# A change to a kernel

A Trainium2 kernel in Tile for eight cores. Each change is traced through the code before it is run; then its result is given, and at the end why.

## The inputs

From the reference program:

~~~python
D_MODEL = 1024
BATCH = 1
SEQ = 512
DEPTH = 1
D_RNN = 1024
RNN_BLOCKS = 4
RNN_BW = D_RNN // RNN_BLOCKS
CONV_W = 4
LRU_C = 8.0
ATT_GROUPS = ((128, 1), (512, 4), (2048, 16))
N_GROUPS = len(ATT_GROUPS)
ATT_HEADS = 8
ATT_HEAD_DIM = 64
ATT_W = ATT_HEADS * ATT_HEAD_DIM
ATT_BLOCK = 128
OFF_XR = 0
OFF_YR = OFF_XR + D_RNN
OFF_Q = OFF_YR + D_RNN
OFF_K = OFF_Q + N_GROUPS * ATT_W
OFF_V = OFF_K + N_GROUPS * ATT_W
OFF_GA = OFF_V + N_GROUPS * ATT_W
OFF_GB = OFF_GA + D_MODEL
N_IN = OFF_GB + D_MODEL
N_EXPERTS = 32
TOP_K = 4
D_FF = D_MODEL
SWIGLU_ALPHA = 1.702
SWIGLU_LIMIT = 7.0
MOE_BLOCK = 128
PLE_DIM = 256
ALPHA = (2.0 * DEPTH) ** 0.25
BETA = (8.0 * DEPTH) ** -0.25
LN_EPS = 1e-5
kernel_name = 'hybrid_rglru_dilated_attn_moe_deepnorm'
_first_inputs = setup_float32
_narrow_inputs = setup_float32
~~~

## The kernel

This version passes the check below. Parts that the changes do not touch are left out, as marked.

~~~python
from contextlib import ExitStack
import numpy as np
import ml_dtypes
import concourse.bass as bass
from concourse import mybir
BF = mybir.dt.bfloat16
I32 = mybir.dt.int32
F32 = mybir.dt.float32
ACT = mybir.ActivationFunctionType
ALU = mybir.AluOpType
AX = mybir.AxisListType
ALPHA = 2.0 ** 0.25
EPS = 1e-5
GROUPS = [list(range(8))]
NEG = -1.0e30
OFF_YR, OFF_Q, OFF_K, OFF_V, OFF_GA, OFF_GB = 1024, 2048, 3584, 5120, 6656, 7680
WBUFS = 16
INFLIGHT = 4
NWARM = 10
CAP = 128
ALL = ("core_a", "core_b", "hbm")
def input_shard_spec():
# ... lines 23 to 37 left out
def _constants():
# ... lines 39 to 43 left out
    cols["iota"] = np.tile(i[None, :], (128, 1))
# ... lines 45 to 53 left out
def kernel(tc, ins, outs):
# ... lines 55 to 62 left out
    with ExitStack() as es:
        cp = es.enter_context(tc.tile_pool(name="cp", bufs=1))
        wp = es.enter_context(tc.tile_pool(name="wp", bufs=WBUFS))
        ex = es.enter_context(tc.tile_pool(name="ex", bufs=1))
        mix = tc.tile_pool(name="mix", bufs=1)
        mx = mix.__enter__()
        ps = tc.tile_pool(name="ps", bufs=4, space=bass.MemoryType.PSUM)
        pp = ps.__enter__()
        def c(name):
            o, n = offs[name]
            return consts[:, o:o + n]
        def f2k(name):
            return mx.tile([128, 512], F32, name=name, tag="f2k", bufs=6)
        def mmt():
            return pp.tile([128, 512], F32, name="mm")
        def tpt():
            return pp.tile([128, 1024], BF, name="tp", tag="mm")
        consts = cp.tile([128, pos], BF, name="consts")
        ident = consts[:, 0:128]
        xs = [mx.tile([128, 1024], BF, name=f"xs{r}", tag="f2k", bufs=6) for r in range(4)]
        x_v = ins["x"][0].rearrange("(i r) d -> i r d", r=4)
        w_in = ins["w_in"][0]
        def load_cols(dst, off, n, eng):
            eng.dma_start(out=dst, in_=w_in[:, bass.ds(off, n)].rearrange("(k p) c -> p k c", p=128))
        vrow = ex.tile([128, 128], BF, name="vrow")
        warm = mx.tile([128, 512], BF, name="warm", tag="f2k", bufs=6)
        nc.vector.memset(warm[:], 0.0)
        vrow2 = mx.tile([128, 128], BF, name="vrow2")
# ... lines 91 to 101 left out
        wxr = mx.tile([128, 8, 256], BF, name="wxr")
        wq01 = mx.tile([128, 8, 128], BF, name="wq01", tag="wz", bufs=3)
        wk01 = mx.tile([128, 8, 128], BF, name="wk01", tag="wz", bufs=3)
        wyr = mx.tile([128, 8, 128], BF, name="wyr", tag="wz", bufs=3)
        wqk2 = mx.tile([128, 8, 128], BF, name="wqk2")
        wv = mx.tile([128, 8, 192], BF, name="wv")
        wga = mx.tile([128, 8, 128], BF, name="wga")
        wgb = mx.tile([128, 8, 128], BF, name="wgb")
        wrg = mx.tile([128, 2, 128], BF, name="wrg")
        wig = mx.tile([128, 2, 128], BF, name="wig")
# ... lines 112 to 129 left out
        def piece(dst, src):
            d = nc.sync.dma_start(out=dst, in_=src)
            if len(flight) >= INFLIGHT:
                tc.add_manual_dep(d.ins, flight[-INFLIGHT].ins.name,
                                  mybir.DependencyInfo(mybir.DependencyClass.Sync, mybir.DependencyReason.DATA),
                                  reason="bulk loads in flight")
            flight.append(d)
        def half(src, q):
            w = wp.tile([128, 8, 512], BF, name="w")
            v = src[:, q * 512:(q + 1) * 512].rearrange("(k p) n -> p k n", p=128)
            for k in range(0, 8, 2):
                piece(w[:, k:k + 2, :], v[:, k:k + 2, :])
            return w
        def big(src):
            return [half(src, q) for q in range(2)]
        def cols_of(w, k, j):
            return w[j // 4][:, k, (j % 4) * 128:(j % 4 + 1) * 128]
        w_rnn = big(ins["w_rnn_out"][0])
        w_att = wp.tile([128, 4, 1024], BF, name="w")
# ... lines 149 to 151 left out
        xr = mx.tile([128, 2, 515], BF, name="xr")
        k0 = mx.tile([128, 512], BF, name="k0")
        k1 = mx.tile([128, 512], BF, name="k1")
# ... lines 155 to 157 left out
        m0 = mx.tile([128, 4, 512], BF, name="m0")
        m1 = mx.tile([128, 128], BF, name="m1")
        nc.gpsimd.memset(m0[:], 0.0)
        nc.gpsimd.memset(m1[:], 0.0)
        fill = nc.gpsimd.to_reg(NEG)
        for r in range(4):
            mv_ = m0[:, r, :].rearrange("p (r j) -> p r j", r=4)
            nc.gpsimd.affine_select(mv_, mv_, [[-1, 4], [-4, 128]], ALU.is_ge, fill, base=r, channel_multiplier=4)
            nc.gpsimd.affine_select(mv_, mv_, [[1, 4], [4, 128]], ALU.is_ge, fill, base=128 - r, channel_multiplier=-4)
        nc.gpsimd.affine_select(m1[:], m1[:], [[-1, 128]], ALU.is_ge, fill, base=0, channel_multiplier=1)
        def own_tokens(dst, src, eng):
            for q in range(2):
                eng.dma_start(out=dst[q * 64:(q + 1) * 64, :], in_=src[:, q * 512:(q + 1) * 512])
        x_own = mx.tile([128, 512], BF, name="x_own")
        own_tokens(x_own, ins["x"][0, bass.ds(pid * 64, 64), :], nc.gpsimd)
        def vec_rows(pool, nm):
            tl = pool.tile([128, 512], BF, name=nm)
            own_tokens(tl, ins[nm][:, :].to_broadcast([64, 1024]), nc.gpsimd)
            return tl
        ln1 = (vec_rows(mx, "ln1_g"), vec_rows(mx, "ln1_b"))
        wr = ex.tile([128, 8, 32], BF, name="wr")
        nc.gpsimd.dma_start(out=wr[:], in_=ins["w_router"][0].rearrange("(k p) e -> p k e", p=128))
        br = ex.tile([1, 32], BF, name="br")
        nc.gpsimd.dma_start(out=br[:], in_=ins["b_router"][:, :])
        mhalf = ex.tile([128, 1], F32, name="mhalf")
        nc.vector.memset(mhalf[:], -0.5)
        quarter = mx.tile([128, 1], F32, name="quarter")
        nc.vector.memset(quarter[:], 0.25)
        ew = [[], [], [], []]
        def load_gate_up(e):
            g_, u_ = ins["w_gate"][0, e], ins["w_up"][0, e]
            g0, u0 = half(g_, 0), half(u_, 0)
            ew[e] += [[g0, half(g_, 1)], [u0, half(u_, 1)]]
        load_gate_up(0)
        load_gate_up(1)
        ew[0].append(big(ins["w_down"][0, 0]))
        vec = mx.tile([128, 13], F32, name="vec")
        sm = mx.tile([128, 8], F32, name="sm")
        diag = mx.tile([128, 8, 128], BF, name="diag")
        xT = mx.tile([128, 8, 512], BF, name="xT")
        xc = mx.tile([128, 2, 512], BF, name="xc")
        qA = mx.tile([128, 512], BF, name="qA")
        qC = mx.tile([64, 512], BF, name="qC")
        k2 = mx.tile([64, 512], BF, name="k2")
        vv = mx.tile([128, 4, 192], BF, name="vv")
        sg = mx.tile([128, 2, 512], BF, name="sg")
        hp = mx.tile([128, 512], BF, name="hp")
        oT = mx.tile([64, 512], BF, name="oT")
        oT_v = oT[:].rearrange("p (i r) -> p r i", r=4)
        def dil(tl, r):
            return tl.rearrange("p (i r) -> p r i", r=4)[:, r, :]
        def zmm(out, wt):
            for k in range(8):
                nc.tensor.matmul(out, lhsT=wt[:, k, :], rhs=xT[:, k, :], start=(k == 0), stop=(k == 7))
        front = tc.manual_schedule(engines={mybir.EngineType.PE, mybir.EngineType.Pool})
        front.__enter__()
        pw = mmt()
        for i in range(NWARM):
            nc.tensor.matmul(pw[:], lhsT=warm[:, 0:128], rhs=warm[:], start=True, stop=True)
        for r in range(4):
            tp = tpt()
# ... lines 219 to 257 left out
        def scores(r):
            s = sc[r] = pp.tile([128, 1024], F32, name="s", bufs=2)
# ... lines 260 to 265 left out
            st = mx.tile([128, 4], F32, name="st", bufs=2)
            nc.vector.tensor_reduce(st[:, 0:1], s[:, 0:768], AX.X, ALU.max)
            nc.vector.tensor_scalar(st[:, 1:2], st[:, 0:1], -0.125, None, ALU.mult)
            pe = mx.tile([128, 768], BF, name="pe", tag="wz", bufs=3)
# ... lines 270 to 273 left out
        def probs_T(r):
            tp = tpt()
            for j in range(6):
                nc.tensor.transpose(tp[:, j * 128:(j + 1) * 128], sc[r][:, j * 128:(j + 1) * 128], ident)
            pt = mx.tile([128, 768], BF, name="pt", tag="wz", bufs=3)
            nc.scalar.copy(pt[:], tp[:, 0:768])
            sc[r] = pt
        def attend(r):
            po = mmt()
            for j in range(6):
                lv = vv[:, j, 0:64] if j < 4 else vv[:, r, (j - 3) * 64:(j - 2) * 64]
                nc.tensor.matmul(po[0:64, 0:128], lhsT=lv, rhs=sc[r][:, j * 128:(j + 1) * 128], start=(j == 0), stop=(j == 5))
            nc.vector.tensor_copy(oT_v[:, r, :], po[0:64, 0:128])
        def merge_gate(i, w):
            pz = mmt()
            zmm(pz[:], w)
            nc.scalar.activation(sg[:, i, :], pz[:], ACT.Tanh, scale=0.5)
            nc.vector.tensor_scalar(sg[:, i, :], sg[:, i, :], 0.5, 0.5, ALU.mult, ALU.add)
        def heat(t, n):
            for i in range(n):
                nc.tensor.matmul(t[:, 0:512], lhsT=ident, rhs=consts[:, 0:512], start=True, stop=True)
# ... lines 295 to 339 left out
        nc.vector.scalar_tensor_tensor(y2[:], y2[:], 1.0, yr[:], ALU.add, ALU.mult)
        nc.vector.scalar_tensor_tensor(hp[:], y2[:], 0.5, hh[:], ALU.mult, ALU.mult)
        merge_gate(1, wgb)
        attend(2)
        probs_T(3)
        ht = pp.tile([128, 1024], F32, name="s", bufs=2)
        heat(ht, 3)
        attend(3)
        g_all = mx.tile([128, 2, 8, 64], BF, name="g_all")
        h_all = mx.tile([128, 8, 64], BF, name="h_all")
        o_all = mx.tile([128, 4, 64], BF, name="o_all")
        with tc.collective(replica_groups=GROUPS, shared_outs=[g_all[:], h_all[:], o_all[:]], sems=4) as cc:
            a2a = "R p (S t) -> S p R t"
            i2 = cc.remote_dma_broadcast_einops(h_all[:], hp[:], remote_sem=cc.sems[2], rearrange=a2a)
            i0 = cc.remote_dma_broadcast_einops(g_all[:, 0], sg[:, 0, :], remote_sem=cc.sems[0], rearrange=a2a)
            i1 = cc.remote_dma_broadcast_einops(g_all[:, 1], sg[:, 1, :], remote_sem=cc.sems[1], rearrange=a2a)
            i3 = cc.remote_dma_broadcast_einops(o_all[:], oT[:], remote_sem=cc.sems[3],
                                                rearrange="R (b a) (S t) -> S (R a) b t", sizes={"a": 16})
            cc.wait_inc(cc.sems[0], i0, acquire=[g_all[:, 0]])
            cc.wait_inc(cc.sems[1], i1, acquire=[g_all[:, 1]])
            cc.wait_inc(cc.sems[2], i2, acquire=[h_all[:]])
            cc.wait_inc(cc.sems[3], i3, acquire=[o_all[:]])
        ya = mmt()
        for j in range(8):
            for k in range(8):
                nc.tensor.matmul(ya[:, j * 64:(j + 1) * 64], lhsT=cols_of(w_rnn, k, j), rhs=h_all[:, k, :],
                                 start=(k == 0), stop=(k == 7))
        t1 = f2k("t1")
        t2 = f2k("t2")
        nc.vector.tensor_mul(t1[:], ya[:], g_all[:, 0].rearrange("p r t -> p (r t)"))
        heat(ht, 10)
        yb = mmt()
        for j in range(8):
            for k in range(4):
                nc.tensor.matmul(yb[:, j * 64:(j + 1) * 64], lhsT=w_att[:, k, j * 128:(j + 1) * 128], rhs=o_all[:, k, :],
                                 start=(k == 0), stop=(k == 3))
        heat(ht, 5)
        mg = mx.tile([128, 8, 64], BF, name="mg")
        for h in range(2):
# ... lines 379 to 381 left out
        pair = ex.tile([128, 128], F32, name="pair")
        nc.vector.tensor_copy(pair[:], c("pair"))
        def by_halves(out, lhs_of, w, n=8, first=True):
            for k in range(n):
                for q in range(2):
                    nc.tensor.matmul(out[q * 64:(q + 1) * 64, :], lhsT=lhs_of(k), rhs=w(k, q),
                                     start=(first and k == 0), stop=(k == n - 1))
        def layer_norm(pool, pq, res, gb, outs_):
            bs = ex.tile([128, 6], F32, name="bs", bufs=2)
            nc.vector.bn_stats(bs[:], res[:])
            mv = ex.tile([128, 8], F32, name="mv", bufs=2)
            nc.vector.bn_aggr(mv[:, 0:2], bs[:])
            nc.vector.tensor_scalar(mv[:, 1:2], mv[:, 1:2], EPS, None, ALU.add)
            nc.tensor.matmul(pq[:, 0:2], lhsT=pair[:], rhs=mv[:, 0:2], start=True, stop=True)
            nc.vector.tensor_copy(mv[:, 2:4], pq[:, 0:2])
            nc.vector.tensor_sub(mv[:, 4:5], mv[:, 0:1], mv[:, 2:3])
            nc.vector.scalar_tensor_tensor(mv[:, 5:6], mv[:, 4:5], mv[:, 4:5], mv[:, 3:4], ALU.mult, ALU.add)
            nc.gpsimd.tensor_tensor(mv[:, 6:7], mv[:, 5:6], mhalf[:], ALU.pow)
            nc.vector.scalar_tensor_tensor(res[:], res[:], mv[:, 2:3], gb[0][:], ALU.subtract, ALU.mult)
            for o in outs_:
                nc.vector.scalar_tensor_tensor(o[:], res[:], mv[:, 6:7], gb[1][:], ALU.mult, ALU.add)
        r1 = ex.tile([128, 512], F32, name="res", bufs=2)
        ph = mmt()
        by_halves(ph, lambda k: mg[:, k, :], lambda k, q: w_out[q][:, k, :])
        nc.vector.scalar_tensor_tensor(r1[:], x_own[:], ALPHA, ph[:], ALU.mult, ALU.add)
        x1 = ex.tile([128, 512], F32, name="x1")
        x1h = ex.tile([128, 512], BF, name="x1h")
        layer_norm(pp, mmt(), r1, ln1, [x1h, x1])
        ps.__exit__(None, None, None)
        mix.__exit__(None, None, None)
        mo = es.enter_context(tc.tile_pool(name="mo", bufs=1, reuse_waits="tile"))
        ps2 = tc.tile_pool(name="ps2", bufs=4, space=bass.MemoryType.PSUM, reuse_waits="tile")
        pp = ps2.__enter__()
        banks = [pp.tile([128, 512], F32, name=f"mm{i}", tag=f"mm{i}", bufs=1) for i in range(4)]
        turn = [0]
        def mm2():
            turn[0] += 1
            return banks[turn[0] % 4]
        def tp2():
            return pp.tile([128, 1024], BF, name="tp", bufs=2)
        for z in banks:
            nc.scalar.mul(z[:], consts[:, 0:512], 0.0)
        x_all = mo.tile([128, 8, 512], BF, name="x_all", tag="land")
        x1l = mo.tile([128, 512], BF, name="x1l")
        nc.vector.tensor_sub(x1l[:], x1[:], x1h[:])
        G = mo.tile([64, 32], BF, name="G")
        G_all = mo.tile([128, 4, 32], BF, name="G_all")
        ccx = tc.collective(replica_groups=GROUPS, shared_outs=[x_all[:], G_all[:]], sems=2)
        cc = ccx.__enter__()
        ix = cc.remote_dma_broadcast_einops(x_all[:], x1h[:], remote_sem=cc.sems[0],
                                            repeat="R (c a) f -> S (R a) c f", sizes={"a": 16})
        xhT = mo.tile([128, 2, 512], BF, name="xhT")
        for i, xx in enumerate((x1h, x1l)):
            tp = tp2()
            for j in range(4):
                nc.tensor.transpose(tp[:, j * 128:(j + 1) * 128], xx[:, j * 128:(j + 1) * 128], ident)
            (nc.vector.tensor_copy if i else nc.scalar.copy)(xhT[:, i, :], tp[:, 0:512])
        pl = mm2()
        nc.tensor.matmul(pl[0:64, 0:32], lhsT=c("ones")[0:1, 0:64], rhs=br[:], start=True, stop=False)
        for i in range(2):
            for j in range(4):
                for q in range(2):
                    nc.tensor.matmul(pl[0:64, 0:32], lhsT=xhT[:, i, j * 128 + q * 64:j * 128 + (q + 1) * 64],
                                     rhs=wr[:, q * 4 + j, :], start=False, stop=(i == 1 and j == 3 and q == 1))
        lg = mo.tile([64, 32], F32, name="lg")
        nc.vector.tensor_copy(lg[:], pl[0:64, 0:32])
        top = mo.tile([64, 8], F32, name="top")
        nc.vector.max(top[:], lg[:])
        msk = mo.tile([64, 32], F32, name="msk")
        nc.vector.tensor_scalar(msk[:], lg[:], top[:, 3:4], None, ALU.is_ge)
        rs = mo.tile([64, 4], F32, name="rs")
        nc.vector.tensor_scalar(rs[:, 0:1], top[:, 0:1], -1.0, None, ALU.mult)
        nc.scalar.activation(lg[:], lg[:], ACT.Exp, bias=rs[:, 0:1])
        nc.vector.tensor_mul(lg[:], lg[:], msk[:])
        nc.vector.tensor_reduce(rs[:, 1:2], lg[:], AX.X, ALU.add)
        nc.vector.reciprocal(rs[:, 2:3], rs[:, 1:2])
        g_made = nc.vector.tensor_scalar(G[:], lg[:], rs[:, 2:3], None, ALU.mult)
        ig = cc.remote_dma_broadcast_einops(G_all[:], G[:], remote_sem=cc.sems[1],
                                            repeat="R (b a) f -> S (R a) b f", sizes={"a": 16})
        at = len(flight)
        load_gate_up(2)
        tc.add_manual_dep(flight[at].ins, g_made.ins.name,
                          mybir.DependencyInfo(mybir.DependencyClass.Sync, mybir.DependencyReason.DATA),
                          reason="gates first")
        ew[1].append(big(ins["w_down"][0, 1]))
        load_gate_up(3)
        ew[2].append(big(ins["w_down"][0, 2]))
        ew[3].append(big(ins["w_down"][0, 3]))
        wple = wp.tile([128, 2, 1024], BF, name="w")
        piece(wple[:], ins["w_ple"][0].rearrange("(k p) n -> p k n", p=128))
        wpg = big(ins["w_ple_gate"][0])
        ln2 = (vec_rows(mo, "ln2_g"), vec_rows(mo, "ln2_b"))
        ln3 = (vec_rows(mo, "ln3_g"), vec_rows(mo, "ln3_b"))
        bd = mo.tile([32, 1024], BF, name="bd")
        nc.gpsimd.dma_start(out=bd[:], in_=ins["b_down"][0])
        bpg = mo.tile([1, 1024], BF, name="bpg")
        nc.gpsimd.dma_start(out=bpg[:], in_=ins["b_ple_gate"][:, :])
        p_own = mo.tile([64, 256], BF, name="p_own")
        nc.gpsimd.dma_start(out=p_own[:], in_=ins["p"][0, 0])
        cc.wait_inc(cc.sems[0], ix, acquire=[x_all[:]])
        cc.wait_inc(cc.sems[1], ig, acquire=[G_all[:]])
        ccx.__exit__(None, None, None)
        GT = mo.tile([32, 64], BF, name="GT")
        tp = tp2()
        nc.tensor.transpose(tp[0:32, 0:64], G[:], ident[0:64, 0:64])
        nc.vector.tensor_copy(GT[:], tp[0:32, 0:64])
        ht = pp.tile([128, 512], F32, name="py", bufs=2)
        heat(ht, 9)
        Gl = mo.tile([128, 4, 4], F32, name="Gl")
        nc.vector.tensor_copy(Gl[:], G_all[:, :, bass.ds(pid * 4, 4)])
        mk = mo.tile([128, 4, 4], BF, name="mk")
        nc.vector.tensor_scalar(mk[:], Gl[:], 0.0, None, ALU.is_gt)
        pc = mm2()
        for b in range(4):
            for b2 in range(b):
                nc.tensor.matmul(pc[:, b * 4:(b + 1) * 4], lhsT=c("ones"), rhs=mk[:, b2, :], start=(b2 == 0), stop=False)
            nc.tensor.matmul(pc[:, b * 4:(b + 1) * 4], lhsT=c("tri"), rhs=mk[:, b, :], start=(b == 0), stop=True)
        for b in range(4):
            nc.tensor.matmul(pc[:, 16:20], lhsT=c("ones"), rhs=mk[:, b, :], start=(b == 0), stop=(b == 3))
        tg = mo.tile([128, 4, 4], F32, name="tg")
        nc.vector.scalar_tensor_tensor(tg[:].rearrange("p b e -> p (b e)"), pc[:, 0:16], 1.0,
                                       mk[:].rearrange("p b e -> p (b e)"), ALU.add, ALU.mult)
        nc.vector.tensor_scalar(tg[:], tg[:], -1.0, None, ALU.add)
        cnt = mo.tile([1, 4], I32, name="cnt")
        nc.vector.tensor_scalar(cnt[:], pc[0:1, 16:20], 1.0, float(CAP), ALU.max, ALU.min)
        full = mo.tile([1, 6], I32, name="full")
        nc.vector.tensor_copy(full[:, 0:4], pc[0:1, 16:20])
        iota = c("iota")
        tgo = mo.tile([128, 4], F32, name="tgo")
        Gh = mo.tile([128, 4, 4], F32, name="Gh")
        nc.vector.tensor_scalar(Gh[:], Gl[:], 0.5, None, ALU.mult)
        def dyn_mm(e, out, lhsT, rhs, start, stop, wide=0):
            srs, move = width[e]
            m = nc.tensor.matmul(out.shape_from_register(srs[0]), lhsT=lhsT, rhs=rhs.shape_from_register(srs[wide]),
                                 start=start, stop=stop)
            tc.add_manual_dep(m.ins, move.ins.name,
                              mybir.DependencyInfo(mybir.DependencyClass.NoSync, mybir.DependencyReason.SCHED_ONLY),
                              reason="shape register")
        def static_mm(e, out, lhsT, rhs, start, stop):
            nc.tensor.matmul(out, lhsT=lhsT, rhs=rhs, start=start, stop=stop)
        def slots(e):
            s0 = mo.tile([128, 4, 128], BF, name="Sel", bufs=2)
            s1 = mo.tile([128, 4, 128], BF, name="SelG", bufs=2)
            if CAP < 128:
                nc.vector.memset(s0[:], 0.0)
                nc.vector.memset(s1[:], 0.0)
            for b in range(4):
                nc.vector.tensor_scalar(s0[:, b, 0:CAP], iota[:, 0:CAP], tg[:, b, e:e + 1], None, ALU.is_equal)
            for b in range(4):
                nc.vector.tensor_scalar(s1[:, b, 0:CAP], iota[:, 0:CAP], tg[:, b, e:e + 1], Gh[:, b, e:e + 1], ALU.is_equal, ALU.mult)
            return s0, s1
        def gather(e, s0, mm_):
            xg = mo.tile([128, 8, 128], BF, name="xg", bufs=2)
            for q in range(2):
                pg = mm2()
                for k4 in range(4):
                    for b in range(4):
                        mm_(e, pg[:, k4 * 128:(k4 + 1) * 128], x_all[:, q * 4 + b, k4 * 128:(k4 + 1) * 128], s0[:, b, :],
                            b == 0, b == 3)
                (nc.vector.tensor_copy if q else nc.scalar.copy)(xg[:, q * 4:(q + 1) * 4, :].rearrange("p k s -> p (k s)"), pg[:])
            return xg
        def swiglu(pg, pu, hT, q):
            gb = mo.tile([128, 512], BF, name="gb", bufs=2)
            ub = mo.tile([128, 512], BF, name="ub", bufs=2)
            tt = mo.tile([128, 512], BF, name="tt", bufs=2)
            nc.vector.tensor_scalar(gb[:], pg[:], 7.0, None, ALU.min)
            nc.scalar.activation(tt[:], gb[:], ACT.Tanh, scale=0.851)
            nc.vector.tensor_scalar(ub[:], pu[:], -7.0, 7.0, ALU.max, ALU.min)
            nc.vector.scalar_tensor_tensor(tt[:], tt[:], 1.0, gb[:], ALU.add, ALU.mult)
            nc.vector.scalar_tensor_tensor(hT[:, q * 4:(q + 1) * 4, :].rearrange("p j s -> p (j s)"), ub[:], 1.0, tt[:],
                                           ALU.add, ALU.mult)
        def gate_up(e, xg):
            hT = mo.tile([128, 8, 128], BF, name="hT", bufs=2)
            for q in range(2):
                pg, pu = mm2(), mm2()
                for (pt_, w, vo) in ((pg, ew[e][0][q], 0), (pu, ew[e][1][q], 32)):
                    for j4 in range(4):
                        j = q * 4 + j4
                        js = slice(j4 * 128, (j4 + 1) * 128)
                        for k in range(8):
                            dyn_mm(e, pt_[:, js], w[:, k, js], xg[:, k, :], k == 0, False)
                        r = vo + e * 8 + j
                        dyn_mm(e, pt_[:, js], vrow[:], ident[:, r:r + 1].to_broadcast([128, 128]), False, True, wide=1)
                swiglu(pg, pu, hT, q)
            return hT
        def down(e, hT):
            ys = mo.tile([128, 1024], BF, name="ys", bufs=4)
            for q in range(2):
                down_half(ew[e][2], hT, ys, q)
            return ys
        def down_half(wd, hT, ys, q):
            py = pp.tile([128, 512], F32, name="py", bufs=2)
            for j in range(8):
                nc.tensor.matmul(py[:], lhsT=hT[:, j, :], rhs=wd[q][:, j, :], start=(j == 0), stop=(j == 7))
            (nc.vector.tensor_copy if q else nc.scalar.copy)(ys[:, q * 512:(q + 1) * 512], py[:])
        def gates_T(s1):
            g = mo.tile([128, 4, 128], BF, name="GTe", bufs=4)
            tp = tp2()
            for b in range(4):
                nc.tensor.transpose(tp[:, b * 128:(b + 1) * 128], s1[:, b, :], ident)
            nc.vector.tensor_copy(g[:].rearrange("p b t -> p (b t)"), tp[:, 0:512])
            return g
        part = mo.tile([128, 4, 1024], BF, name="part")
        s0, s1 = slots(0)
        xg = gather(0, s0, static_mm)
        width = []
        for e in range(4):
            n = nc.tensor.value_load(cnt[0:1, e:e + 1], min_val=1, max_val=CAP)
            srs = [nc.tensor.shape_register(2 * e + i) for i in range(2)]
            width.append((srs, nc.tensor.move_shape(srs, [[(1, n)], [(0, n)]])))
        mka = mo.tile([128, 4, 32], BF, name="mka")
        nc.vector.tensor_scalar(mka[:], G_all[:], 0.0, None, ALU.is_gt)
        pa = mm2()
        for b in range(4):
            nc.tensor.matmul(pa[:, 0:32], lhsT=c("ones"), rhs=mka[:, b, :], start=(b == 0), stop=(b == 3))
        nc.vector.tensor_reduce(full[:, 4:5], pa[0:1, 0:32], AX.X, ALU.max)
        fullest = nc.values_load(full[0:1, 4:5], min_val=0, max_val=512)
        ys, GTe, hT = [], [], []
        def overflow(e, blk, ov):
            f_hT, f_ys, f_gt = hT[3], y3, GTe[0]
            wg, wu, wd = ew[3][0], ew[3][1], ew[2][2]
            nc.vector.tensor_scalar(tgo[:], tg[:, :, e], float(-CAP * blk), None, ALU.add)
            for b in range(4):
                nc.vector.tensor_scalar(s0[:, b, 0:CAP], iota[:, 0:CAP], tgo[:, b:b + 1], None, ALU.is_equal)
                nc.vector.tensor_scalar(s1[:, b, 0:CAP], iota[:, 0:CAP], tgo[:, b:b + 1], Gh[:, b, e:e + 1], ALU.is_equal, ALU.mult)
            for q in range(2):
                pg = mm2()
                for k4 in range(4):
                    for b in range(4):
                        nc.tensor.matmul(pg[:, k4 * 128:(k4 + 1) * 128], lhsT=x_all[:, q * 4 + b, k4 * 128:(k4 + 1) * 128],
                                         rhs=s0[:, b, :], start=(b == 0), stop=(b == 3))
                nc.scalar.copy(xg[:, q * 4:(q + 1) * 4, :].rearrange("p k s -> p (k s)"), pg[:])
            for q in range(2):
                pg, pu = mm2(), mm2()
                for pt_, w, vo in ((pg, wg[q], 0), (pu, wu[q], 32)):
                    for j4 in range(4):
                        js = slice(j4 * 128, (j4 + 1) * 128)
                        r = vo + e * 8 + q * 4 + j4
                        for k in range(8):
                            nc.tensor.matmul(pt_[:, js], lhsT=w[:, k, js], rhs=xg[:, k, :], start=(k == 0), stop=False)
                        nc.tensor.matmul(pt_[:, js], lhsT=vrow[:], rhs=ident[:, r:r + 1].to_broadcast([128, 128]),
                                         start=False, stop=True)
                swiglu(pg, pu, f_hT, q)
            for b in range(4):
                tp = tp2()
                nc.tensor.transpose(tp[:, 0:128], s1[:, b, :], ident)
                nc.vector.tensor_copy(f_gt[:, b, :], tp[:, 0:128])
            for q in range(2):
                down_half(wd, f_hT, f_ys, q)
                for b in range(4):
                    po = mm2()
                    nc.tensor.matmul(po[:], lhsT=f_gt[:, b, :], rhs=f_ys[:, q * 512:(q + 1) * 512], start=True, stop=True)
                    sl = slice(q * 512, (q + 1) * 512)
                    nc.vector.tensor_add(ov[:, b, sl], po[:], ov[:, b, sl])
        def overflow_all():
            counts = [nc.values_load(full[0:1, e:e + 1], min_val=0, max_val=512) for e in range(4)]
            ov, got = (t[:].rearrange("p k n -> p (k n)").rearrange("p (b n) -> p b n", b=4) for t in ew[3][2])
            nc.vector.memset(ov, 0.0)
            for e in range(4):
                with tc.If(counts[e] > CAP):
                    for w, src in ((ew[3][0], "w_gate"), (ew[3][1], "w_up"), (ew[2][2], "w_down")):
                        for q in range(2):
                            v = ins[src][0, e][:, q * 512:(q + 1) * 512].rearrange("(k p) n -> p k n", p=128)
                            nc.sync.dma_start(out=w[q][:], in_=v)
                    overflow(e, 1, ov)
                    for blk in range(2, -(-512 // CAP)):
                        with tc.If(counts[e] > CAP * blk):
                            overflow(e, blk, ov)
            with tc.collective(replica_groups=GROUPS, shared_outs=[got], sems=1) as cc:
                inc = cc.remote_dma_broadcast_einops(got, ov, remote_sem=cc.sems[0], rearrange="R (S a) b f -> S (R a) b f")
                cc.wait_inc(cc.sems[0], inc, acquire=[got])
            po = mm2()
            for q in range(2):
                for b in range(4):
                    nc.tensor.matmul(po[q * 64:(q + 1) * 64, :], lhsT=c("sel")[:, b * 64:(b + 1) * 64],
                                     rhs=got[:, b, q * 512:(q + 1) * 512], start=(b == 0), stop=(b == 3))
            nc.vector.scalar_tensor_tensor(x1[:], po[:], 1.0 / ALPHA, x1[:], ALU.mult, ALU.add)
        def combine_first():
            for q in range(2):
                for b in range(4):
                    po = mm2()
                    for i in range(3):
                        nc.tensor.matmul(po[:], lhsT=GTe[i][:, b, :], rhs=ys[i][:, q * 512:(q + 1) * 512],
                                         start=(i == 0), stop=(i == 2))
                    (nc.vector.tensor_copy if b % 2 else nc.scalar.copy)(part[:, b, q * 512:(q + 1) * 512], po[:])
        for e in range(4):
            hT.append(gate_up(e, xg))
            GTe.append(gates_T(s1))
            if e < 3:
                s0, s1 = slots(e + 1)
                xg = gather(e + 1, s0, dyn_mm)
            if e > 0:
                ys.append(down(e - 1, hT[e - 1]))
        pT = mo.tile([128, 2, 64], BF, name="pT")
        tp = tp2()
        for k in range(2):
            nc.tensor.transpose(tp[:, k * 64:(k + 1) * 64], p_own[:, k * 128:(k + 1) * 128], ident[0:64, 0:64])
        nc.vector.tensor_copy(pT[:].rearrange("p k t -> p (k t)"), tp[:, 0:128])
        front.__exit__(None, None, None)
        front = tc.manual_schedule(engines={mybir.EngineType.PE, mybir.EngineType.Pool, mybir.EngineType.Activation,
                                            mybir.EngineType.DVE})
        front.__enter__()
        y3 = mo.tile([128, 1024], BF, name="ys", bufs=4)
        down_half(ew[3][2], hT[3], y3, 0)
        combine_first()
        p_all = wp.tile([128, 4, 1024], BF, name="w")
        with tc.collective(replica_groups=GROUPS, shared_outs=[p_all[:]], sems=2) as cc:
            incs = []
            for q in range(2):
                sl = slice(q * 512, (q + 1) * 512)
                if q:
                    down_half(ew[3][2], hT[3], y3, 1)
                for b in range(4):
                    po = mm2()
                    nc.tensor.matmul(po[:], lhsT=GTe[3][:, b, :], rhs=y3[:, sl], start=True, stop=(b % 2 == 1))
                    if b % 2:
                        nc.vector.tensor_add(part[:, b, sl], po[:], part[:, b, sl])
                    else:
                        nc.tensor.matmul(po[:], lhsT=ident, rhs=part[:, b, sl], start=False, stop=True)
                        nc.scalar.copy(part[:, b, sl], po[:])
                incs.append(cc.remote_dma_broadcast_einops(p_all[:, :, sl], part[:, :, sl], remote_sem=cc.sems[q],
                                                           rearrange="R (S a) b f -> S (R a) b f"))
            for q in range(2):
                cc.wait_inc(cc.sems[q], incs[q], acquire=[p_all[:, :, q * 512:(q + 1) * 512]])
        ple = mo.tile([128, 512], F32, name="ple")
        pq = mm2()
        by_halves(pq, lambda k: pT[:, k, :], lambda k, q: wple[:, k, q * 512:(q + 1) * 512], n=2)
        nc.vector.tensor_scalar(ple[:], pq[:], 0.5, None, ALU.mult)
        with tc.If(fullest > CAP):
            overflow_all()
        r2 = ex.tile([128, 512], F32, name="res", bufs=2)
        ph = mm2()
        for q in range(2):
            nc.tensor.matmul(ph[q * 64:(q + 1) * 64, :], lhsT=GT[:], rhs=bd[:, q * 512:(q + 1) * 512], start=True, stop=False)
        for q in range(2):
            for b in range(4):
                nc.tensor.matmul(ph[q * 64:(q + 1) * 64, :], lhsT=c("sel")[:, b * 64:(b + 1) * 64],
                                 rhs=p_all[:, b, q * 512:(q + 1) * 512], start=False, stop=(b == 3))
        nc.vector.scalar_tensor_tensor(r2[:], x1[:], ALPHA, ph[:], ALU.mult, ALU.add)
        x2 = mo.tile([128, 512], F32, name="x2")
        x2h = mo.tile([128, 512], BF, name="x2h")
        layer_norm(pp, mm2(), r2, ln2, [x2h, x2])
        x2T = mo.tile([128, 4, 128], BF, name="x2T")
        tp = tp2()
        for j in range(4):
            nc.tensor.transpose(tp[:, j * 128:(j + 1) * 128], x2h[:, j * 128:(j + 1) * 128], ident)
        nc.vector.tensor_copy(x2T[:].rearrange("p k t -> p (k t)"), tp[:, 0:512])
        r3 = ex.tile([128, 512], F32, name="res", bufs=2)
        ph = mm2()
        for q in range(2):
            nc.tensor.matmul(ph[q * 64:(q + 1) * 64, :], lhsT=c("ones")[0:1, 0:64], rhs=bpg[:, q * 512:(q + 1) * 512],
                             start=True, stop=False)
        by_halves(ph, lambda k: x2T[:, k % 4, (k // 4) * 64:(k // 4 + 1) * 64], lambda k, q: wpg[q][:, k, :], first=False)
        tt = mo.tile([128, 512], F32, name="tg3")
        nc.scalar.activation(tt[:], ph[:], ACT.Tanh, scale=0.5)
        nc.vector.scalar_tensor_tensor(tt[:], tt[:], 1.0, ple[:], ALU.add, ALU.mult)
        nc.vector.scalar_tensor_tensor(r3[:], x2[:], ALPHA, tt[:], ALU.mult, ALU.add)
        xo = mo.tile([128, 512], BF, name="xo")
        layer_norm(pp, mm2(), r3, ln3, [xo])
        every = mo.tile([128, 8, 512], BF, name="every", tag="land")
        with tc.collective(replica_groups=GROUPS, shared_outs=[every[:]], sems=1) as cc:
            inc = cc.remote_dma_broadcast_einops(every[:], xo[:], remote_sem=cc.sems[0],
                                                 repeat="R (c a) f -> S (R a) c f", sizes={"a": 16})
            cc.wait_inc(cc.sems[0], inc, acquire=[every[:]])
        o_v = outs[0][0].rearrange("(r b a) d -> b r a d", r=8, b=4)
        for b in range(4):
            for q in range(2):
                (nc.sync if b % 2 else nc.scalar).dma_start(out=o_v[b][:, :, q * 512:(q + 1) * 512], in_=every[:, q * 4 + b, :])
        front.__exit__(None, None, None)
        ps2.__exit__(None, None, None)
~~~

## The check

Each version is built for the chip and then run in the instruction-level simulator with its race detector on. The run must end, and the outputs must be finite and agree with the reference within bounds. A version can fail by a data race, a semaphore race, a deadlock, NaN or inf, wrong values, a read of memory that it has not written, or a refusal by the build. The simulator fills memory that was never written with NaN and refuses most reads of bytes that still belong to an earlier tile. Tile gives a tile its slot at its first write; tiles of one tag take their slots in the order in which the code first writes them, while other ready work may be reordered; a deadlock over slots is found when the kernel is built. The race detector takes semaphore waits and drains, with what follows from them, as order. Queue order serves between TensorE's matmuls and transposes, except in the row-tile case below; on another engine it does not order a compute instruction's write after an earlier compute instruction's read, whatever the distance. It also counts as data races, when nothing orders them, two engines on one PSUM bank and 32-partition quadrant, reads included; two matmuls from different row tiles of one tiling mode into one bank and quadrant; and two Pool instructions in which different Q7 cores both read or both write the same 16 partitions, the cores being counted from each operand's start partition. A wait on an engine's compute instruction covers its earlier compute instructions. Most reads of SBUF or PSUM bytes last written under another tensor's name are refused, padding included.

## Change 1, to the kernel above

~~~diff
--- before.py
+++ after.py
@@ -170,9 +170,9 @@
                 eng.dma_start(out=dst[q * 64:(q + 1) * 64, :], in_=src[:, q * 512:(q + 1) * 512])
         x_own = mx.tile([128, 512], BF, name="x_own")
         own_tokens(x_own, ins["x"][0, bass.ds(pid * 64, 64), :], nc.gpsimd)
-        def vec_rows(pool, nm):
+        def vec_rows(pool, nm, eng=nc.gpsimd):
             tl = pool.tile([128, 512], BF, name=nm)
-            own_tokens(tl, ins[nm][:, :].to_broadcast([64, 1024]), nc.gpsimd)
+            own_tokens(tl, ins[nm][:, :].to_broadcast([64, 1024]), eng)
             return tl
         ln1 = (vec_rows(mx, "ln1_g"), vec_rows(mx, "ln1_b"))
         wr = ex.tile([128, 8, 32], BF, name="wr")
@@ -181,6 +181,9 @@
         nc.gpsimd.dma_start(out=br[:], in_=ins["b_router"][:, :])
         mhalf = ex.tile([128, 1], F32, name="mhalf")
         nc.vector.memset(mhalf[:], -0.5)
+        eps_row = ex.tile([128, 2], F32, name="eps_row")
+        nc.vector.memset(eps_row[:, 0:1], 0.0)
+        nc.vector.memset(eps_row[:, 1:2], EPS)
         quarter = mx.tile([128, 1], F32, name="quarter")
         nc.vector.memset(quarter[:], 0.25)
         ew = [[], [], [], []]
@@ -194,7 +197,7 @@
         vec = mx.tile([128, 13], F32, name="vec")
         sm = mx.tile([128, 8], F32, name="sm")
         diag = mx.tile([128, 8, 128], BF, name="diag")
-        xT = mx.tile([128, 8, 512], BF, name="xT")
+        xT = ex.tile([128, 8, 512], BF, name="xT", tag="land")
         xc = mx.tile([128, 2, 512], BF, name="xc")
         qA = mx.tile([128, 512], BF, name="qA")
         qC = mx.tile([64, 512], BF, name="qC")
@@ -359,6 +362,10 @@
             cc.wait_inc(cc.sems[1], i1, acquire=[g_all[:, 1]])
             cc.wait_inc(cc.sems[2], i2, acquire=[h_all[:]])
             cc.wait_inc(cc.sems[3], i3, acquire=[o_all[:]])
+        x_all = ex.tile([128, 8, 512], BF, name="x_all", tag="land")
+        G_all = ex.tile([128, 4, 32], BF, name="G_all")
+        ccx = tc.collective(replica_groups=GROUPS, shared_outs=[x_all[:], G_all[:]], sems=2)
+        cc = ccx.__enter__()
         ya = mmt()
         for j in range(8):
             for k in range(8):
@@ -387,16 +394,16 @@
                     nc.tensor.matmul(out[q * 64:(q + 1) * 64, :], lhsT=lhs_of(k), rhs=w(k, q),
                                      start=(first and k == 0), stop=(k == n - 1))
         def layer_norm(pool, pq, res, gb, outs_):
+            nc.tensor.matmul(pq[:, 0:2], lhsT=pair[:], rhs=eps_row[:], start=True, stop=False)
             bs = ex.tile([128, 6], F32, name="bs", bufs=2)
             nc.vector.bn_stats(bs[:], res[:])
             mv = ex.tile([128, 8], F32, name="mv", bufs=2)
             nc.vector.bn_aggr(mv[:, 0:2], bs[:])
-            nc.vector.tensor_scalar(mv[:, 1:2], mv[:, 1:2], EPS, None, ALU.add)
-            nc.tensor.matmul(pq[:, 0:2], lhsT=pair[:], rhs=mv[:, 0:2], start=True, stop=True)
-            nc.vector.tensor_copy(mv[:, 2:4], pq[:, 0:2])
-            nc.vector.tensor_sub(mv[:, 4:5], mv[:, 0:1], mv[:, 2:3])
-            nc.vector.scalar_tensor_tensor(mv[:, 5:6], mv[:, 4:5], mv[:, 4:5], mv[:, 3:4], ALU.mult, ALU.add)
+            nc.tensor.matmul(pq[:, 0:2], lhsT=pair[:], rhs=mv[:, 0:2], start=False, stop=True)
+            nc.vector.tensor_sub(mv[:, 4:5], mv[:, 0:1], pq[:, 0:1])
+            nc.vector.scalar_tensor_tensor(mv[:, 5:6], mv[:, 4:5], mv[:, 4:5], pq[:, 1:2], ALU.mult, ALU.add)
             nc.gpsimd.tensor_tensor(mv[:, 6:7], mv[:, 5:6], mhalf[:], ALU.pow)
+            nc.vector.tensor_copy(mv[:, 2:3], pq[:, 0:1])
             nc.vector.scalar_tensor_tensor(res[:], res[:], mv[:, 2:3], gb[0][:], ALU.subtract, ALU.mult)
             for o in outs_:
                 nc.vector.scalar_tensor_tensor(o[:], res[:], mv[:, 6:7], gb[1][:], ALU.mult, ALU.add)
@@ -421,13 +428,9 @@
             return pp.tile([128, 1024], BF, name="tp", bufs=2)
         for z in banks:
             nc.scalar.mul(z[:], consts[:, 0:512], 0.0)
-        x_all = mo.tile([128, 8, 512], BF, name="x_all", tag="land")
-        x1l = mo.tile([128, 512], BF, name="x1l")
+        x1l = mo.tile([128, 512], BF, name="x1l", tag="x1l")
         nc.vector.tensor_sub(x1l[:], x1[:], x1h[:])
         G = mo.tile([64, 32], BF, name="G")
-        G_all = mo.tile([128, 4, 32], BF, name="G_all")
-        ccx = tc.collective(replica_groups=GROUPS, shared_outs=[x_all[:], G_all[:]], sems=2)
-        cc = ccx.__enter__()
         ix = cc.remote_dma_broadcast_einops(x_all[:], x1h[:], remote_sem=cc.sems[0],
                                             repeat="R (c a) f -> S (R a) c f", sizes={"a": 16})
         xhT = mo.tile([128, 2, 512], BF, name="xhT")
@@ -467,17 +470,17 @@
         load_gate_up(3)
         ew[2].append(big(ins["w_down"][0, 2]))
         ew[3].append(big(ins["w_down"][0, 3]))
+        ln2 = (vec_rows(mo, "ln2_g", nc.sync), vec_rows(mo, "ln2_b", nc.sync))
+        ln3 = (vec_rows(mo, "ln3_g", nc.sync), vec_rows(mo, "ln3_b", nc.sync))
+        bd = mo.tile([32, 1024], BF, name="bd")
+        nc.sync.dma_start(out=bd[:], in_=ins["b_down"][0])
+        bpg = mo.tile([1, 1024], BF, name="bpg")
+        nc.sync.dma_start(out=bpg[:], in_=ins["b_ple_gate"][:, :])
+        p_own = mo.tile([64, 256], BF, name="p_own")
+        nc.sync.dma_start(out=p_own[:], in_=ins["p"][0, 0])
         wple = wp.tile([128, 2, 1024], BF, name="w")
         piece(wple[:], ins["w_ple"][0].rearrange("(k p) n -> p k n", p=128))
         wpg = big(ins["w_ple_gate"][0])
-        ln2 = (vec_rows(mo, "ln2_g"), vec_rows(mo, "ln2_b"))
-        ln3 = (vec_rows(mo, "ln3_g"), vec_rows(mo, "ln3_b"))
-        bd = mo.tile([32, 1024], BF, name="bd")
-        nc.gpsimd.dma_start(out=bd[:], in_=ins["b_down"][0])
-        bpg = mo.tile([1, 1024], BF, name="bpg")
-        nc.gpsimd.dma_start(out=bpg[:], in_=ins["b_ple_gate"][:, :])
-        p_own = mo.tile([64, 256], BF, name="p_own")
-        nc.gpsimd.dma_start(out=p_own[:], in_=ins["p"][0, 0])
         cc.wait_inc(cc.sems[0], ix, acquire=[x_all[:]])
         cc.wait_inc(cc.sems[1], ig, acquire=[G_all[:]])
         ccx.__exit__(None, None, None)
@@ -531,7 +534,7 @@
                 nc.vector.tensor_scalar(s1[:, b, 0:CAP], iota[:, 0:CAP], tg[:, b, e:e + 1], Gh[:, b, e:e + 1], ALU.is_equal, ALU.mult)
             return s0, s1
         def gather(e, s0, mm_):
-            xg = mo.tile([128, 8, 128], BF, name="xg", bufs=2)
+            xg = mo.tile([128, 8, 128], BF, name="xg", bufs=3)
             for q in range(2):
                 pg = mm2()
                 for k4 in range(4):
@@ -583,22 +586,23 @@
             return g
         part = mo.tile([128, 4, 1024], BF, name="part")
         s0, s1 = slots(0)
-        xg = gather(0, s0, static_mm)
+        xgs = [gather(0, s0, static_mm)]
         width = []
         for e in range(4):
             n = nc.tensor.value_load(cnt[0:1, e:e + 1], min_val=1, max_val=CAP)
             srs = [nc.tensor.shape_register(2 * e + i) for i in range(2)]
             width.append((srs, nc.tensor.move_shape(srs, [[(1, n)], [(0, n)]])))
-        mka = mo.tile([128, 4, 32], BF, name="mka")
-        nc.vector.tensor_scalar(mka[:], G_all[:], 0.0, None, ALU.is_gt)
-        pa = mm2()
-        for b in range(4):
-            nc.tensor.matmul(pa[:, 0:32], lhsT=c("ones"), rhs=mka[:, b, :], start=(b == 0), stop=(b == 3))
-        nc.vector.tensor_reduce(full[:, 4:5], pa[0:1, 0:32], AX.X, ALU.max)
-        fullest = nc.values_load(full[0:1, 4:5], min_val=0, max_val=512)
         ys, GTe, hT = [], [], []
+        def fullest_expert():
+            mka = mo.tile([128, 4, 32], BF, name="mka")
+            nc.vector.tensor_scalar(mka[:], G_all[:], 0.0, None, ALU.is_gt)
+            pa = mm2()
+            for b in range(4):
+                nc.tensor.matmul(pa[:, 0:32], lhsT=c("ones"), rhs=mka[:, b, :], start=(b == 0), stop=(b == 3))
+            nc.vector.tensor_reduce(full[:, 4:5], pa[0:1, 0:32], AX.X, ALU.max)
+            return nc.values_load(full[0:1, 4:5], min_val=0, max_val=512)
         def overflow(e, blk, ov):
-            f_hT, f_ys, f_gt = hT[3], y3, GTe[0]
+            xg, f_hT, f_ys, f_gt = xgs[3], hT[3], y3, GTe[0]
             wg, wu, wd = ew[3][0], ew[3][1], ew[2][2]
             nc.vector.tensor_scalar(tgo[:], tg[:, :, e], float(-CAP * blk), None, ALU.add)
             for b in range(4):
@@ -665,11 +669,14 @@
                                          start=(i == 0), stop=(i == 2))
                     (nc.vector.tensor_copy if b % 2 else nc.scalar.copy)(part[:, b, q * 512:(q + 1) * 512], po[:])
         for e in range(4):
-            hT.append(gate_up(e, xg))
-            GTe.append(gates_T(s1))
-            if e < 3:
-                s0, s1 = slots(e + 1)
-                xg = gather(e + 1, s0, dyn_mm)
+            hT.append(gate_up(e, xgs[e]))
+            for e2 in ((1, 2), (3,), (), ())[e]:
+                GTe.append(gates_T(s1))
+                s0, s1 = slots(e2)
+                xgs.append(gather(e2, s0, dyn_mm))
+            if e == 1:
+                GTe.append(gates_T(s1))
+                fullest = fullest_expert()
             if e > 0:
                 ys.append(down(e - 1, hT[e - 1]))
         pT = mo.tile([128, 2, 64], BF, name="pT")
@@ -682,15 +689,14 @@
                                             mybir.EngineType.DVE})
         front.__enter__()
         y3 = mo.tile([128, 1024], BF, name="ys", bufs=4)
-        down_half(ew[3][2], hT[3], y3, 0)
         combine_first()
+        for q in range(2):
+            down_half(ew[3][2], hT[3], y3, q)
         p_all = wp.tile([128, 4, 1024], BF, name="w")
         with tc.collective(replica_groups=GROUPS, shared_outs=[p_all[:]], sems=2) as cc:
             incs = []
             for q in range(2):
                 sl = slice(q * 512, (q + 1) * 512)
-                if q:
-                    down_half(ew[3][2], hT[3], y3, 1)
                 for b in range(4):
                     po = mm2()
                     nc.tensor.matmul(po[:], lhsT=GTe[3][:, b, :], rhs=y3[:, sl], start=True, stop=(b % 2 == 1))
@@ -707,20 +713,28 @@
         pq = mm2()
         by_halves(pq, lambda k: pT[:, k, :], lambda k, q: wple[:, k, q * 512:(q + 1) * 512], n=2)
         nc.vector.tensor_scalar(ple[:], pq[:], 0.5, None, ALU.mult)
+        ht = pp.tile([128, 512], F32, name="py", bufs=2)
+        heat(ht, 8)
         with tc.If(fullest > CAP):
             overflow_all()
+        every = wp.tile([128, 8, 512], BF, name="w")
+        ccx = tc.collective(replica_groups=GROUPS, shared_outs=[every[:]], sems=1)
+        cc = ccx.__enter__()
         r2 = ex.tile([128, 512], F32, name="res", bufs=2)
         ph = mm2()
         for q in range(2):
             nc.tensor.matmul(ph[q * 64:(q + 1) * 64, :], lhsT=GT[:], rhs=bd[:, q * 512:(q + 1) * 512], start=True, stop=False)
         for q in range(2):
+            heat(ht, 4)
             for b in range(4):
                 nc.tensor.matmul(ph[q * 64:(q + 1) * 64, :], lhsT=c("sel")[:, b * 64:(b + 1) * 64],
                                  rhs=p_all[:, b, q * 512:(q + 1) * 512], start=False, stop=(b == 3))
+        heat(ht, 5)
         nc.vector.scalar_tensor_tensor(r2[:], x1[:], ALPHA, ph[:], ALU.mult, ALU.add)
         x2 = mo.tile([128, 512], F32, name="x2")
         x2h = mo.tile([128, 512], BF, name="x2h")
         layer_norm(pp, mm2(), r2, ln2, [x2h, x2])
+        heat(ht, 8)
         x2T = mo.tile([128, 4, 128], BF, name="x2T")
         tp = tp2()
         for j in range(4):
@@ -736,13 +750,12 @@
         nc.scalar.activation(tt[:], ph[:], ACT.Tanh, scale=0.5)
         nc.vector.scalar_tensor_tensor(tt[:], tt[:], 1.0, ple[:], ALU.add, ALU.mult)
         nc.vector.scalar_tensor_tensor(r3[:], x2[:], ALPHA, tt[:], ALU.mult, ALU.add)
-        xo = mo.tile([128, 512], BF, name="xo")
+        xo = mo.tile([128, 512], BF, name="xo", tag="x1l")
         layer_norm(pp, mm2(), r3, ln3, [xo])
-        every = mo.tile([128, 8, 512], BF, name="every", tag="land")
-        with tc.collective(replica_groups=GROUPS, shared_outs=[every[:]], sems=1) as cc:
-            inc = cc.remote_dma_broadcast_einops(every[:], xo[:], remote_sem=cc.sems[0],
-                                                 repeat="R (c a) f -> S (R a) c f", sizes={"a": 16})
-            cc.wait_inc(cc.sems[0], inc, acquire=[every[:]])
+        inc = cc.remote_dma_broadcast_einops(every[:], xo[:], remote_sem=cc.sems[0],
+                                             repeat="R (c a) f -> S (R a) c f", sizes={"a": 16})
+        cc.wait_inc(cc.sems[0], inc, acquire=[every[:]])
+        ccx.__exit__(None, None, None)
         o_v = outs[0][0].rearrange("(r b a) d -> b r a d", r=8, b=4)
         for b in range(4):
             for q in range(2):
~~~

### Trace

1. The diff in order.
   - `vec_rows` takes an engine.
   - `eps_row` [128,2] F32 is new in `ex`.
   - `xT` moves from `mx` to `ex`, tag "land".
   - `x_all` (tag "land") and `G_all` move to `ex`, and their collective opens before `ya`.
   - `layer_norm` seeds `pq` with an `eps_row` matmul and reads PSUM directly.
   - `x1l` gets a tag, shared with `xo`.
   - The `ln2`, `ln3`, `bd`, `bpg` and `p_own` loads go to `nc.sync`, ahead of `wple`.
   - `xg` gets three buffers and becomes the list `xgs`; gathers run earlier, and the fullest count moves into a function.
   - `combine_first` precedes both halves of `down_half`.
   - `ht` ("py") with `heat` spans the `If`.
   - `every` moves to `wp`, and its collective opens earlier.

2. `layer_norm` arithmetic. `eps_row[:, 0:1]` is 0.0 and `eps_row[:, 1:2]` is EPS; both columns are memset before use. The matmul of `pair` with `eps_row` gives (0, EPS × column sum of `pair`), and the second matmul, `start=False`, adds pair × (mean, var). Formerly EPS was added to `mv[:, 1:2]` before the same matrix, so by linearity the sums agree. Does another `start=True` strike the bank in between? `pq` is its own tile, and only bn_stats and bn_aggr on DVE lie between the two matmuls. The Trainium skill's PSUM page says a matmul without `first_mm` adds where the bit is set, and the first matmul sets it in columns 0 and 1.

3. Operands of the new reads. `tensor_sub(mv[:, 4:5], mv[:, 0:1], pq[:, 0:1])` has one PSUM tensor input. The next instruction has in0 and its scalar in SBUF and in1 = `pq[:, 1:2]`. The PSUM page allows one PSUM tensor input per VectorE instruction, so both are legal. Pool's pow reads `mv[:, 5:6]` and writes `mv[:, 6:7]`, while DVE's later copy writes `mv[:, 2:3]`: disjoint bytes. Column 2 is written before `mv[:, 2:3]` is the scalar, and column 3 is no longer read.

4. "land" in `ex`: xT is [128,8,512] BF, 8192 bytes, and x_all is the same shape, one buffer. xT's readers are the `zmm` calls, the last printed being `merge_gate(1, wgb)`, which comes before the collective. x_all's first writes are remote, and its tile is named in `shared_outs`, so the slot's earlier readers precede the opening. A wait on those PE reads needs nothing issued later, so no cycle arises. `G_all` is filled by 8 × 16 = 128 partitions and acquired by `wait_inc` on `sems[1]`. The send `ix` still follows the writes of `x1h`. The `ps` and `mix` pools now close inside the open collective; nothing printed ties them to it.

5. Space after the change, in bytes per partition.
   - `ex`: vrow 256, wr 512, br 64, mhalf and eps_row 64, land 8192, G_all 256, pair 512, bs and mv 128, res 4096, x1 2048, x1h 1024 = 17152.
   - `wp`: 16 × 8192 = 131072.
   - `mo`: x1l 1024, G 64, xhT 2048, router scratch 320, ln 4096, bd and bpg 4096, p_own 512, GT 128, small count tiles 320, Sel and SelG 4096, xg 6144, gb/ub/tt 6144, hT 4096, ys 8192, GTe 4096, part 8192, mka and pT 512, ple/x2/x2h/x2T/tg3 8192 = 62272.
   - Sum: 210496 against about 208 KiB (about 212,800), leaving about 2,300 for `consts`.
   - The visible names ident, iota, ones, tri and pair (128 columns each) and sel (256) make 896 columns, 1792 bytes; about 500 remain.
   - `_constants` is partly left out, so the last bytes stay open. The change adds 1056 net here. In the first phase xT moves between pools at no cost.

6. Loop trips.
   - e=0: gate_up(0); GTe[0] from s1 of slots(0), slots(1), gather(1); GTe[1], slots(2), gather(2).
   - e=1: gate_up(1); GTe[2], slots(3), gather(3); then GTe[3] from slots(3), `fullest_expert`, down(0).
   - e=2: gate_up(2), down(1). e=3: gate_up(3), down(2).

   The GTe indices match the experts. xg of expert 3 takes the first of three slots, whose reader gate_up(0) is done. Sel for slots(2) takes slots(0)'s buffer after gather(0) and `gates_T`. hT[2] waits for down(0) at e=1, which is earlier. `overflow` names `xgs[3]`, and s0 and s1 are those of slots(3), all written.

7. Stale columns. Dynamic widths leave old data in the banks. These were zeroed by `nc.scalar.mul(z[:], consts[:, 0:512], 0.0)` and afterwards hold finite products. `gate_up` reads only n columns of xg. Stale slots meet zero columns of SelG, so finite times zero contributes nothing, whatever the new rotation of `mm2`.

8. Does `ht` starve "py"? It has two buffers. `ht` is written before the `If` and again after it, so it holds one slot throughout. `down_half` inside `overflow` takes py tiles in turn. With strict rotation the second would want ht's slot, freed only after the `If`: a cycle. Slots however come from a free pool, and each py is released by its copy into `ys`, so the other slot serves them one by one. It closes on that allocation rule, with less margin than before. `heat` writes a bank that nobody reads.

9. `wp` count: the left-out lines presumably hold `w_out` as two tiles. Then wpg ends at tile 32, p_all is 33 and `every` is 34. Live then are expert 3's gate/up (4), w_down 2 and 3 (4), wple and wpg (3): 11 of 16, with p_all 12. Room remains for `every`, and the overflow path writes only live weight tiles of its own. The `If`'s inner collective closes before `every`'s opens.

10. Sync loads. The small loads follow w_down 3, whose slots free after gate_up(1), long before pT needs `p_own`. wpg's last half waits for gate_up(2), whose weights were queued earlier. HWDGE may not cast. The input spec is left out, but `w_in` and the weights go uncast into BF tiles by sync, and `every` leaves in BF the same way, so a BF source is the likely reading.

11. `combine_first` before `down_half(…, 0)` uses ys[0..2] and GTe[0..2], ready by then; y3 is the fourth `ys`. `xo` follows x1l's transposes in its slot.

12. Forecast: no fault is certain. The riskiest new access is `ht` held across the `If`, closed by free-pool slots with each py released at `(nc.vector.tensor_copy if q else nc.scalar.copy)(ys[...], py[:])`. Next comes the tight space sum, which fits by about 500 bytes on the visible constants. The version is expected to pass.

Verdict before the run: it passes the check (chance of passing: 77 in 100).

### Result

The version deadlocked.

~~~text
concourse.bass_interp.DeadlockException: Deadlock detected!
Tile py_2408 (needed by I-2128, BassTileConditionalBlock from kernel.py::718) is waiting for a slot of tag 'py' (without tag= or offset=, a tile's tag is its name) of pool 'ps2' (bufs=2); only 1 of that tag's slots is held (by py_2119), but this control-flow block can't start until as many are free as its body uses.
If the tiles on a line above must be live at the same time, raise bufs= for their tag or give some of them another tag.
Core 0, ins I-5248, InstRemoteDMABroadcastHostgenTriggerAnt from kernel.py::722 deadlocked waiting for instruction I-2128, BassTileConditionalBlock from kernel.py::718 to start in instruction I-5248
Core 0, ins I-5248, InstRemoteDMABroadcastHostgenTriggerAnt from kernel.py::722 deadlocked waiting for instruction I-5237, InstRemoteWaitInc from kernel.py::656 to start in instruction I-5248
Core 0, ins I-5248, InstRemoteDMABroadcastHostgenTriggerAnt from kernel.py::722 deadlocked waiting for instruction I-5234, InstRemoteDMABroadcastHostgenTriggerAnt from kernel.py::654 to start in instruction I-5248
Core 0, ins I-5249, InstRegisterAlu from kernel.py::722 deadlocked waiting for instruction I-5248, InstRemoteDMABroadcastHostgenTriggerAnt from kernel.py::722 to start in instruction I-5249
Core 0, ins I-5249, InstRegisterAlu from kernel.py::722 deadlocked waiting for instruction I-5235, InstRegisterAlu from kernel.py::654 to start in instruction I-5249
Core 0, ins I-5249, InstRegisterAlu from kernel.py::722 deadlocked waiting for instruction I-5236, InstRemoteDMABroadcastHostgenTriggerAnt from kernel.py::655 to start in instruction I-5249
Core 0, ins I-5251, InstMatmult from kernel.py::726 deadlocked waiting for instruction I-4981, InstTensorTensor from kernel.py::639 to complete in instruction I-5251
Core 0, ins I-5251, InstMatmult from kernel.py::726 deadlocked waiting for instruction I-4215, InstTensorTensor from kernel.py::639 to complete in instruction I-5251
[cut]
~~~

## Trying a fix

The message's first lines say that py_2408, needed by conditional block I-2128 at line 718, lacks a slot: `py` of `ps2` has two, and py_2119 holds one. py_2119 is the `ht` written by `heat(ht, 8)` before `with tc.If(fullest > CAP):`. The change also writes it after the arm, in `heat(ht, 4)`, `heat(ht, 5)` and the last `heat(ht, 8)`, so it is released only behind the block. `overflow` calls `down_half` twice, one py tile a call, so the block's body uses both py slots, and the block starts only with both free. Trace step 8 saw the cycle but dismissed it by serving the body one slot at a time. The lines of 722 and 726 wait behind the block. A repair can end that `ht` before the `If`; a second tile after it keeps every `heat`, whereas a third buffer would need another PSUM bank, and none is free. No other printed slot tile spans the `If` into a tag its body allocates.

~~~diff
--- before.py
+++ after.py
@@ -718,4 +718,5 @@
         with tc.If(fullest > CAP):
             overflow_all()
+        ht = pp.tile([128, 512], F32, name="py", bufs=2)
         every = wp.tile([128, 8, 512], BF, name="w")
         ccx = tc.collective(replica_groups=GROUPS, shared_outs=[every[:]], sems=1)
~~~

The first `ht` now ends with its eight matmuls, so both py slots are free when the block starts. The second `ht` is first written by `heat(ht, 4)` after the arm, when the body's py tiles are released, and nothing later takes a py slot. Banks stay at four mm, two tp and two py, and SBUF is unchanged. The remaining risk is a fault the deadlock hid, in the early collectives or the moved `every`; that is judged moderate. Chance of passing: 85 in 100.

The patched version passed the check.

The pass confirms that ending the first `ht` before the `If` lets the block start, and that no hidden fault shows in the simulator; it was not run on a chip. The patch cures the fault for the check and keeps every `heat`. It gives up only the single tile across the block, whose start now waits for the first eight matmuls. Giving the earlier `heat` an `mm2()` bank would be another place to mend; no run tested that.

## Why change 1 failed

The rule that decides the case is the message's own: here the block can start only when as many `py` slots are free as its body uses. Tile schedules what is inside an `If` as one discrete unit, so the copies into `ys` that release each `py` inside the arm cannot make up for a slot that is missing at its start. The unchanged kernel was protected because its "py" `ht` was last used at `heat(ht, 9)`, long before the `If`.

On a chip. The build stops while the instructions are being ordered, so no program exists and nothing reaches a chip.

The trace in hindsight. Step 8 visited the exact place and closed it wrongly. It saw that `ht` "holds one slot throughout", then assumed that "the other slot serves them one by one", as if the arm's tiles took slots singly while it ran. The printed lines gave the count to compare: `bufs=2`, two `down_half` calls per `overflow`, and `heat(ht, 4)` after the `If`. Step 12 then named this access the riskiest and rested the pass on the same assumption.

The patched version passed with the space and the `wp` tiles unchanged, so the doubts of steps 5 and 9, which rested on left-out lines, brought no fault.

To carry over. When a tile is written before a Tile `If`, not used inside it, and used again after it, count its slot as unavailable to the block, and compare what is left of that tag's `bufs` with the number of slots the block's body uses.
